# A change to a kernel

A Trainium2 kernel in raw Bass. Each change is traced through the code before it is run; then its result is given, and at the end why.

## The inputs

From the reference program:

~~~python
D_MODEL = 2048
BATCH = 1
SEQ = 256
DEPTH = 1
PLE_DIM = 256
HGRN_HEADS = 8
HGRN_HEAD_DIM = 128
HGRN_WIDTH = HGRN_HEADS * HGRN_HEAD_DIM
HGRN_CHUNK = 64
MOBA_HEADS = 8
MOBA_HEAD_DIM = 128
MOBA_WIDTH = MOBA_HEADS * MOBA_HEAD_DIM
MOBA_BLOCK = 256
MOBA_TOPK = 3
MOBA_QBLOCK = 64
ROPE_THETA = 10000.0
N_GROUPS = 4
EXPERTS_PER_GROUP = 8
N_EXPERTS = N_GROUPS * EXPERTS_PER_GROUP
TOPK_IN_GROUP = 2
D_EXPERT = 512
MOE_ROW_BLOCK = 128
IN_COLS = 4 * HGRN_WIDTH + 3 * MOBA_WIDTH + 2 * D_MODEL
EPS = 1e-6
NEG_INF = -1e30
kernel_name = "hybrid_hgrn2_moba_hmoe_block"
_drawn_inputs = setup_inputs
def setup_inputs(seed: int = 0) -> dict:
    key = jax.random.key(seed)
    ks = jax.random.split(key, 20)
    f32 = jnp.float32
    nrm = lambda k, shape, s: jax.random.normal(k, shape, f32) * s
    gain = lambda k, shape: 1.0 + 0.02 * jax.random.normal(k, shape, f32)
    return {
        "x": nrm(ks[0], (BATCH, SEQ, D_MODEL), 1.0),
        "p": nrm(ks[1], (DEPTH, BATCH, SEQ, PLE_DIM), 1.0),
        "norm_mix_g": gain(ks[2], (DEPTH, D_MODEL)),
        "w_in": nrm(ks[3], (DEPTH, D_MODEL, IN_COLS), D_MODEL ** -0.5),
        "hgrn_lb_raw": nrm(ks[4], (DEPTH + 1, HGRN_WIDTH), 0.5),
        "hgrn_norm_g": gain(ks[5], (DEPTH, HGRN_HEAD_DIM)),
        "w_up_hgrn": nrm(ks[6], (DEPTH, HGRN_WIDTH, D_MODEL), HGRN_WIDTH ** -0.5),
        "w_up_moba": nrm(ks[7], (DEPTH, MOBA_WIDTH, D_MODEL), MOBA_WIDTH ** -0.5),
        "w_out": nrm(ks[8], (DEPTH, D_MODEL, D_MODEL), D_MODEL ** -0.5),
        "norm_ffn_g": gain(ks[9], (DEPTH, D_MODEL)),
        "w_router_group": nrm(ks[10], (DEPTH, D_MODEL, N_GROUPS), D_MODEL ** -0.5),
        "w_router_expert": nrm(ks[11], (DEPTH, D_MODEL, N_EXPERTS), D_MODEL ** -0.5),
        "w_exp_gate": nrm(ks[12], (DEPTH, N_EXPERTS, D_MODEL, D_EXPERT), D_MODEL ** -0.5),
        "w_exp_up": nrm(ks[13], (DEPTH, N_EXPERTS, D_MODEL, D_EXPERT), D_MODEL ** -0.5),
        "w_exp_down": nrm(ks[14], (DEPTH, N_EXPERTS, D_EXPERT, D_MODEL), D_EXPERT ** -0.5),
        "norm_ple_g": gain(ks[15], (DEPTH, D_MODEL)),
        "w_ple_gate": nrm(ks[16], (DEPTH, D_MODEL, D_MODEL), D_MODEL ** -0.5),
        "w_ple_proj": nrm(ks[17], (DEPTH, PLE_DIM, D_MODEL), PLE_DIM ** -0.5),
        "norm_final_g": gain(ks[18], (D_MODEL,)),
    }
def setup_inputs(seed=0):
    import zlib
    import numpy as np
    out = dict(_drawn_inputs(seed))
    spreads = {}
    factors = {'hgrn_norm_g': 3.319, 'norm_ple_g': 49.601, 'norm_final_g': 8.09, 'norm_ffn_g': 2.817}
    for name, (base, spread) in spreads.items():
        noise = np.random.default_rng([zlib.crc32(name.encode()), seed]).standard_normal(out[name].shape)
        drawn = base * np.exp(spread * noise) if base else spread * noise
        out[name] = __import__('jax').numpy.asarray(drawn.astype(out[name].dtype))
    for name, factor in factors.items():
        out[name] = (out[name] * factor).astype(out[name].dtype)
    return out
~~~

## The kernel

This version passes the check below. Parts that the changes do not touch are left out, as marked.

~~~python
from contextlib import ExitStack
import concourse.bass as bass
import numpy as np
from concourse import mybir
F32 = mybir.dt.float32
F32R = mybir.dt.float32r
I32 = mybir.dt.int32
U8 = mybir.dt.uint8
ALU = mybir.AluOpType
ACT = mybir.ActivationFunctionType
AX = mybir.AxisListType
P = 128
TOK = 256
TT = TOK // P
D = 2048
DC = D // P
HEADS = 8
HW = HEADS * P
EXPERTS, GROUPS = 32, 4
PER_GROUP = EXPERTS // GROUPS
FE = 512
FC = FE // P
SLOTS = 2 * TOK
WIN = 64
PLE = 256
EPS = 1e-6
SCALE = float(P) ** -0.5
RING = 3
HALF = 4096
BITE = 1024
PER_HALF = HALF // BITE
BUFS = 4
MAX_PASSES = EXPERTS + SLOTS // WIN
MAX_PAIRS = MAX_PASSES // 2
TIMES = MAX_PASSES + 2
N_IN, N_UP, N_OUT, N_PLE = 22, 8, 4, 4
IN_BITES, UP_BITES = DC // 2, HEADS // 2
FIRST_UP = N_IN * IN_BITES
FIRST_OUT = FIRST_UP + N_UP * UP_BITES
DENSE = FIRST_OUT + N_OUT * IN_BITES
PASS = 24
PAIR = 2 * PASS
assert DENSE % (PER_HALF * RING) == 0 and PASS % (PER_HALF * RING) == 0
DENSE_HALVES, PLE_HALVES = DENSE // PER_HALF, N_PLE * IN_BITES // PER_HALF
U_HF, U_HI, U_HOG, U_MQ, U_MV, U_GA, U_GB, U_UPH, U_UPM, U_OUT, U_END = (
# ... lines 46 to 51 stand in the diff
AT_FOLD_G, AT_FOLD_U, AT_SELT = 12, 20, 16
AT_GATE_OUT, AT_SILU, AT_UP_OUT, AT_HID, AT_SELT_OUT = 11, 16, 19, 24, 21
AT_Y, AT_COMB = 2, 2
LAG = 3
CONSTS = dict(ident=128, rot=128, cos=256, sin=256, causal=128, before=128, ones=128, zeros=64, desc=8, fold=64, times=42)
LEARNED = dict(g_mix=16, g_ffn=16, g_ple=16, g_hgrn=1, lb_raw=16)
def last_bite(block):
    return block * IN_BITES + IN_BITES - 1 if block < N_IN else (
        FIRST_UP + (block - N_IN + 1) * UP_BITES - 1 if block < N_IN + N_UP
        else FIRST_OUT + (block - N_IN - N_UP + 1) * IN_BITES - 1)
def at_rotate(k):
    return last_bite(U_MQ // 2 + k // 2) + 4 + 2 * (k % 2)
def block_ending(g):
    for block in range(N_IN + N_UP + N_OUT):
        if last_bite(block) == g:
            return block
    return None
def columns(table):
    out, at = {}, 0
    for name, n in table.items():
        out[name] = (at, at + n)
        at += n
    return out, at
CONST_AT, N_CONST = columns(CONSTS)
LEARNED_AT, N_LEARNED = columns(LEARNED)
def build_layer(nc, x, pt, halves, ple_proj, learned, router, consts, iota_row, masks, w_gate, w_up,
                w_down, g_final, out):
    projected = nc.dram_tensor("projected", [TT, P, D], F32).ap()
    gate_v = w_gate.rearrange("e (p j) f -> e p (j f)", p=P).rearrange("e p (two f) -> two e p f", two=2)
    up_v = w_up.rearrange("e (p j) f -> e p (j f)", p=P).rearrange("e p (two f) -> two e p f", two=2)
    down_v = w_down.rearrange("e (two c p) d -> two e p c d", two=2, p=P)
    with ExitStack() as ctx:
        def sb(name, shape, dt=F32):
            return ctx.enter_context(nc.sbuf_tensor(name, shape, dt))
        def sem(name):
            return ctx.enter_context(nc.semaphore(name))
# ... lines 88 to 102 left out
        stat = sb("stat", [P, 192])
# ... lines 104 to 132 left out
        XW = SLOTS + WIN
# ... lines 134 to 149 left out
        sel = over("sel", work_at, SLOTS, TT * SLOTS)[:, :].rearrange("p (t s) -> p t s", t=TT)
# ... lines 151 to 156 left out
        iota = work[:, 0:SLOTS]
# ... lines 158 to 171 left out
        EXPERT_OF, SLOT_OF, OFF_OF, PASSES, PAIRS = 0, TIMES, 2 * TIMES, 3 * TIMES, 3 * TIMES + 1
# ... lines 173 to 185 left out
        names = ("sq_done ms_ready root_ready h_ready hT_bank hT_hi_out hT_out rot_ready roped "
                 "fk_sig lvl_ready lvl_done off_copied o_ready osq_done oms_ready oroot_ready on_ready oT_ready "
                 "oh_hi_out oh_done s_ready mx_ready exp_done pn_ready pT_ready pT_out pv_ready om_out om_hi_out "
                 "om_done lb_exp lb_max sum_ready merged_hi_out merged_ready x_again router_in logits_ready "
                 "gexp_in gexp_out wexp_in wexp_out onehot_ready counts_ready sel_ready big_filled "
                 "big_act big_dve padded tab_ready win_hi_out win_ready cols_ready pair_ready selT_ready selT_out gu_out folded "
# ... lines 192 to 194 left out
        block = ctx.enter_context(nc.Block())
# ... lines 196 to 212 left out
        @block.sync
        def _(sp):
# ... lines 215 to 277 left out
            sp.wait_ge(s["win_ready"], passes + 2)
# ... lines 279 to 293 left out
        @block.gpsimd
        def _(pool):
# ... lines 296 to 305 left out
                pool.wait_ge(s["merged_hi_out"], i + 1)
                tt(lo, part, hi.bitcast(F32), ALU.subtract).then_inc(s["merged_ready"], 1)
            def window(a, slot, hi_count):
                src = xg_T[:, :, bass.ds(slot, WIN)]
                copy(win[a][:, :, 0:WIN], src).then_inc(s["win_hi_out"], 1)
                pool.wait_ge(s["win_hi_out"], hi_count)
                tt(wait_taker, ident[0:1, 0:1], ident[0:1, 0:1], ALU.mult).then_inc(s["win_hi_out"], 1)
                tt(win[a][:, :, WIN:P], src, win[a][:, :, 0:WIN].bitcast(F32), ALU.subtract)\
                    .then_inc(s["win_ready"], 1)
            pool.wait_ge(s["h_split"], 4)
            tt(h_lo[:, :], h_tok, h_hi[:, :].bitcast(F32), ALU.subtract).then_inc(s["h_lo_ready"], 1)
            pool.wait_ge(s["big_act"], DC)
            nc.gpsimd.memset(xg_T[:, :, SLOTS:XW], 0.0).then_inc(s["padded"], 1)
            for a in range(2):
                other = rows_of[1 - a]
                nc.gpsimd.memset(hid_hi[a][:, :, other].bitcast(F32), 0.0).then_inc(s["padded"], 1)
                nc.gpsimd.memset(hid_lo[a][:, :, other].bitcast(F32), 0.0).then_inc(s["padded"], 1)
            pool.wait_ge(s["padded"], 5)
            def index(first, n, top):
                return pool.value_load(tab[0:1, bass.ds(n + first, 1)], min_val=0, max_val=top)
            def pair_part(n, count, turned=None):
                slots = [index(SLOT_OF + a, n, SLOTS) for a in range(2)]
                offs = [index(OFF_OF + a, n, WIN) for a in range(2)]
                if turned is not None:
                    pool.wait_ge(s["selT_ready"], turned)
                for a in range(2):
                    copy(sel_cols[:, :, rows_of[a]], selw[:, :, bass.ds(slots[a], WIN)]).then_inc(s["cols_ready"], 1)
                for a in range(2):
                    copy(own[:, rows_of[a]], steps[:, bass.ds(offs[a], WIN)]).then_inc(s["cols_ready"], 1)
                pool.wait_ge(s["cols_ready"], count)
# ... lines 336 to 343 stand in the diff
                for a in range(2):
                    slot = index(SLOT_OF + a + 2, m * 2, SLOTS)
                    pool.wait_ge(bite_used, start + (at[a] + GU))
                    window(a, slot, m * 4 + (2 * a + 3))
                pair_part(m * 2 + 2, m * 4 + 8, m + 1)
            next_pair(0, DENSE, FIRST_AT)
            with pool.Fori(1, pairs) as m:
                next_pair(m, pair_start(m), PAIR_AT)
        @block.scalar
        def _(act):
            count = [0]
            def then(ins):
                count[0] += 1
                ins.then_inc(act_step, 1)
                act.wait_ge(act_step, count[0])
            def squares(n, into, src):
                for t in range(TT):
                    if n == 0:
                        act.wait_ge(x_in[t], 16)
                    nc.scalar.activation(into[:, t * D:(t + 1) * D], src[t], ACT.Square,
                                         accum_out=stat[:, 2 * n + t:2 * n + t + 1]).then_inc(s["sq_done"], 1)
            def root_table():
                nc.scalar.activation(stat[:, 190:191], stat[:, 8:9], ACT.Sqrt)
            def part_squares(v):
                c, t = v // 2, v % 2
                w = slice(512 * c, 512 * (c + 1))
                nc.scalar.activation(squares_of[t][:, w], x_t[t][:, w], ACT.Square,
                                     accum_out=stat[:, 16 + 4 * t + c:17 + 4 * t + c]).then_inc(s["sq_done"], 1)
            def root(n):
                act.wait_ge(s["ms_ready"], n + 1)
                nc.scalar.activation(stat[:, 8 + 2 * n:10 + 2 * n], stat[:, 8 + 2 * n:10 + 2 * n],
# ... lines 375 to 403 left out
            lb = stat[:, 32:48]
# ... lines 405 to 425 left out
                    nc.scalar.activation(mv_tok[:, t * HW + 512 * c:t * HW + 512 * (c + 1)], bank[:, :],
                                         ACT.Copy).then_inc(free, 1)
                elif u < U_UPH:
                    if u == U_GA:
                        act.wait_ge(s["lvl_done"], LEVELS)
                        act.wait_ge(s["off_copied"], 1)
                    if u == U_GB:
                        act.wait_ge(s["s_ready"], 2)
                    dst, base = (gate_a, U_GA) if u < U_GB else (gate_b, U_GB)
                    w = slice(512 * (u - base), 512 * (u - base + 1))
                    nc.scalar.activation(dst[:, w], bank[:, :], ACT.Sigmoid).then_inc(free, 1)
            def softmax(r):
                act.wait_ge(s["mx_ready"], r + 1)
                sm = xtok[:, 1536 * r:1536 * (r + 1)].rearrange("p (h s) -> p h s", h=4)
                for h in range(4):
                    for t, (a, b) in enumerate(((0, 128), (128, 384))):
                        k = 4 * t + h
                        nc.scalar.activation(sm[:, h, a:b], sm[:, h, a:b], ACT.Exp,
                                             bias=stat[:, 112 + k:113 + k], scale=SCALE,
                                             accum_out=stat[:, 120 + k:121 + k]).then_inc(s["exp_done"], 1)
            for g in range(LAG, DENSE + LAG):
                if g >= BUFS:
                    hi_dense(g)
                block = block_ending(g - LAG)
                if block is not None and block < U_UPH // 2:
                    evacuate(2 * block)
                    evacuate(2 * block + 1)
                if block == U_END // 2 - 1:
                    root_table()
                if block is not None and block >= U_OUT // 2:
# ... lines 456 to 462 stand in the diff
                    act.wait_ge(s["lvl_done"], LEVELS)
                    nc.scalar.activation(sc_off, big[:, 0:1024].rearrange("p (h t) -> p h t", h=HEADS),
                                         ACT.Copy).then_inc(s["off_copied"], 1)
                if g == AT_O + LAG:
                    act.wait_ge(s["o_ready"], 1)
                    act.wait_ge(s["roped"], 8)
                    nc.scalar.activation(work[:, :], big[:, :], ACT.Square).then_inc(s["osq_done"], 1)
                if g == AT_O + LAG + 2:
                    act.wait_ge(s["oms_ready"], 1)
                    nc.scalar.activation(stat[:, 48:64], stat[:, 48:64], ACT.Sqrt).then_inc(s["oroot_ready"], 1)
                if g == AT_OT + LAG:
                    act.wait_ge(s["oT_ready"], 1)
                    act.wait_ge(s["lvl_done"], LEVELS)
                    nc.scalar.activation(oh_hi[:, :], big[:, :], ACT.Copy, scale=learnt("g_hgrn"))\
                      .then_inc(s["oh_hi_out"], 1)
                for r, at in enumerate(AT_ATT):
                    if g == at + LAG + 2:
                        softmax(r)
                    if g == at + 20:
                        act.wait_ge(s["pv_ready"], r + 1)
                        nc.scalar.activation(work[:, 1024 * r:1024 * (r + 1)], mid[:, :], ACT.Copy)\
                          .then_inc(s["om_out"], 1)
            root(1)
            def projected_out(v):
                act.wait_ge(s["proj_done"], v + 1)
                if v >= 4:
                    act.wait_ge(proj_saved[v % 4], 16)
                nc.scalar.activation(stage[:, v % 4, :], proj_bank(v), ACT.Copy).then_inc(s["proj_out"], 1)
            projected_out(0)
            projected_out(1)
            act.wait_ge(s["h_ready"], 2 * TT)
            for t in range(TT):
                w = slice(t * D, (t + 1) * D)
                for dst in (h_hi, h_tok):
                    nc.scalar.activation(dst[:, w], x_t[t], ACT.Copy, scale=stat[:, 10 + t:11 + t])\
# ... lines 498 to 509 left out
            for j in range(DC):
# ... lines 511 to 514 left out
                nc.scalar.activation(xg_T[:, j, 0:SLOTS], big[:, 512 * (j % 4):512 * (j % 4 + 1)], ACT.Copy,
# ... lines 516 to 538 left out
            for b in range(LAG, PAIR - DOWN + LAG):
# ... lines 540 to 543 left out
            with act.Fori(1, pairs) as m:
                for b in range(LAG, PAIR + LAG):
# ... lines 546 to 551 left out
            for b in range(LAG, DOWN + LAG + 1):
                hi_later(pairs, b)
                if b == LAG:
# ... lines 555 to 557 left out
            act.wait_ge(s["win_ready"], pairs * 2 + 2)
# ... lines 559 to 569 left out
            for b in range(LAG + 1, N_PLE * IN_BITES + LAG):
                if b < N_PLE * IN_BITES:
                    hi_later(pairs, DOWN + b)
                if (b - LAG) % IN_BITES == 1 and b - LAG > IN_BITES:
                    part_of_x4((b - LAG) // IN_BITES - 1)
                if (b - LAG) % IN_BITES == IN_BITES - 1:
                    for t in range(TT):
                        v = 2 * ((b - LAG) // IN_BITES) + t
                        if t == 0:
                            act.wait_ge(s["p_first"], v // 2 + 1)
                        else:
                            act.wait_ge(bite_used, pair_start(pairs) + (DOWN + b - LAG + 1))
# ... lines 582 to 589 left out
            nc.scalar.activation(times_g[:, D:2 * D], times_g[:, D:2 * D], ACT.Copy, scale=stat[:, 15:16])\
                .then_inc(s["fin_act"], 1)
        @block.vector
        def _(dve):
            count = [0]
            tt, ts, stt = nc.vector.tensor_tensor, nc.vector.tensor_scalar, nc.vector.scalar_tensor_tensor
            def then(ins):
                count[0] += 1
                ins.then_inc(dve_step, 1)
                dve.wait_ge(dve_step, count[0])
            def factors(n):
                parts = n > 0
                dve.wait_ge(s["sq_done"], 8 * n + 2)
                r = stat[:, 8 + 2 * n:10 + 2 * n]
                if parts:
                    then(nc.vector.tensor_reduce(r, stat[:, 16:24].rearrange("p (t c) -> p t c", t=TT), AX.X, ALU.add))
                ts(r, r if parts else stat[:, 0:2], 1.0 / D, EPS, ALU.mult, ALU.add).then_inc(s["ms_ready"], 1)
                dve.wait_ge(s["root_ready"], n + 1)
                if n == 3:
                    nc.vector.reciprocal(r, r).then_inc(s["r_ready"], 1)
                    dve.wait_ge(s["r_ready"], 1)
                    return r
                then(nc.vector.reciprocal(r, r))
# ... lines 613 to 616 left out
            def turned(n, gain):
                for j in range(DC):
                    dve.wait_ge(s["hT_bank"], DC * n + 2 * (j // 2) + 2)
                    q = (j // 2 % 4) * 512 + 256 * (j % 2)
                    ts(hT[:, j, :], big[:, q:q + 256], gain[:, j:j + 1], None, ALU.mult)\
                        .then_inc(s["big_dve"], 1)
            def turned_lo(k, gain):
                for j in range(DC):
                    dve.wait_ge(s["hT_hi_out"], DC * k + 2 * (j // 2) + 2)
                    q = (j // 2 % 4) * 512 + 256 * (j % 2)
                    stt(hT_lo[:, j, :], big[:, q:q + 256], gain[:, j:j + 1], hT_hi[:, j, :].bitcast(F32),
                        ALU.mult, ALU.subtract).then_inc(s["hT_out"], 1)
                    if k == 0 and j in (3, 7):
                        lo_dense(j // 2 - 1)
                        lo_dense(j // 2)
            def lo(slot, quarter, buf, ready):
                at = slice(BITE * buf, BITE * (buf + 1))
                dve.wait_ge(hi_ready, ready)
                tt(bite_lo[:, at], ring[slot][:, BITE * quarter:BITE * (quarter + 1)], bite_hi[:, at].bitcast(F32),
                   ALU.subtract).then_inc(lo_ready, 1)
            def lo_dense(g):
                lo(g // PER_HALF % RING, g % PER_HALF, g % BUFS, g + 1)
            def lo_later(m, b):
                slot, quarter, buf, _, number = later(m, b)
                lo(slot, quarter, buf, number + 1)
            factors(0)
            turned_lo(0, learnt("g_mix"))
            dve.wait_ge(masks_in, 16)
            then(nc.vector.tensor_copy(mask[:, :, :], work[:, 0:7 * P].rearrange("p (n t) -> p n t", n=7)))
            lb = stat[:, 32:48]
            raw = learnt("lb_raw")
# ... lines 648 to 659 stand in the diff
                for h in range(2 * (u - U_HF), 2 * (u - U_HF) + 2):
                    w = slice(TOK * h, TOK * (h + 1))
                    ts(f_T[:, w], f_T[:, w], lbc[:, h:h + 1], lbv[:, h:h + 1], ALU.mult, ALU.add)
                    ins = ts(k_T[:, w], k_T[:, w], lbc[:, h:h + 1], None, ALU.mult)
                then(ins)
            def rope(k):
                raw_u = (mq_T, mk_T)[k // 4][:, 512 * (k % 4):512 * (k % 4 + 1)].rearrange("p (h t) -> p h t", h=2)
                tmp = work[:, 0:512].rearrange("p (h t) -> p h t", h=2)
                wide = lambda n: const(n).unsqueeze(1).broadcast_to([P, 2, TOK])
                dve.wait_ge(s["rot_ready"], k + 1)
                rot_ps = mid[:, 0:512].rearrange("p (h t) -> p h t", h=2)
                then(tt(tmp, rot_ps, wide("sin"), ALU.mult))
                then(tt(raw_u, raw_u, wide("cos"), ALU.mult))
                ins = tt(raw_u, raw_u, tmp, ALU.add)
                ins.then_inc(s["roped"], 1)
                dve.wait_ge(s["roped"], k + 1)
            def level(n):
                dve.wait_ge(s["lvl_done"], n + 1)
                sc = xtok[:, 0:2048].rearrange("p (m t) -> p m t", m=16)
                ps = big[:, :].rearrange("p (m t) -> p m t", m=16)
                if n == 0:
                    then(tt(sc, ps, ident.unsqueeze(1).broadcast_to([P, 16, P]), ALU.mult))
                    tt(q_T, q_T, f_T, ALU.mult).then_inc(s["lvl_ready"], 1)
                    dve.wait_ge(s["lvl_ready"], n + 2)
                    return
                if n < LEVELS - 1:
                    L = 1 << (n - 1)
                    then(nc.vector.copy_predicated(sc, mask[:, n - 1, :].unsqueeze(1).broadcast_to([P, 16, P]), ps))
                    m = HEADS * TOK // (2 * L)
                    two = lambda ap: ap.rearrange("p (m two l) -> p m two l", m=m, two=2)
# ... lines 690 to 696 left out
                    ts(stat[:, 188:189], lbv[:, 0:1], 1.0, None, ALU.mult).then_inc(s["lvl_ready"], 1)
            def hgrn_mean():
                dve.wait_ge(s["osq_done"], 1)
                r = stat[:, 48:64]
                then(nc.vector.tensor_reduce(r, work[:, :].rearrange("p (m v) -> p m v", m=16), AX.X, ALU.add))
                ts(r, r, 1.0 / P, EPS, ALU.mult, ALU.add).then_inc(s["oms_ready"], 1)
            def hgrn_norm():
                r = stat[:, 48:64]
                dve.wait_ge(s["oroot_ready"], 1)
                then(nc.vector.reciprocal(r, r))
# ... lines 707 to 710 left out
            def scores(r):
# ... lines 712 to 715 left out
                tt(sm[:, :, 0:3:2, :], ps[:, :, 0:3:2, :], bias, ALU.add)
                then(nc.vector.tensor_copy(sm[:, :, 1, :], ps[:, :, 1, :]))
                flat = xtok[:, 1536 * r:1536 * (r + 1)].rearrange("p (h s) -> p h s", h=4)
                mx = stat[:, 112:120]
# ... lines 720 to 722 left out
            def probabilities(r):
                flat = xtok[:, 1536 * r:1536 * (r + 1)].rearrange("p (h s) -> p h s", h=4)
                dve.wait_ge(s["exp_done"], 8 * (r + 1))
                rs = stat[:, 120:128]
                then(nc.vector.reciprocal(rs, rs))
                then(tt(flat[:, :, 0:128], flat[:, :, 0:128], rs[:, 0:4].unsqueeze(2).broadcast_to([P, 4, 128]), ALU.mult))
                tt(flat[:, :, 128:384], flat[:, :, 128:384], rs[:, 4:8].unsqueeze(2).broadcast_to([P, 4, 256]),
                   ALU.mult).then_inc(s["pn_ready"], 1)
            def probs_out(r):
                dve.wait_ge(s["pT_ready"], r + 1)
                if r:
                    dve.wait_ge(s["pv_ready"], r)
                nc.vector.tensor_copy(probs_T.rearrange("p (h s) -> p h s", h=4),
                                      big[:, :].rearrange("p (h s) -> p h s", h=4)[:, :, 0:384])\
                    .then_inc(s["pT_out"], 1)
            def gated(u):
                unit_stands(dve, u)
                if u == U_UPH:
                    dve.wait_ge(bank_free[1], U_UPH // 2)
                    dve.wait_ge(bank_free[0], U_UPH // 2)
                w = slice(512 * ((u - U_UPH) % 8), 512 * ((u - U_UPH) % 8 + 1))
                gate = gate_a if u < U_UPM else gate_b
                tt(gate[:, w], gate[:, w], acc[u % 2][:, :], ALU.mult).then_inc(bank_free[u % 2], 1)
                dve.wait_ge(bank_free[u % 2], u // 2 + 1)
                if u >= U_UPM:
                    tt(gate_a[:, w], gate_a[:, w], gate_b[:, w], ALU.add).then_inc(s["sum_ready"], 1)
            def added(u):
                if u == U_OUT:
                    dve.wait_ge(s["x_again"], 16 * TT)
                unit_stands(dve, u)
                c, t = (u - U_OUT) // 2, (u - U_OUT) % 2
                xs = x_t[t][:, 512 * c:512 * (c + 1)]
# ... lines 755 to 760 stand in the diff
                    forget(2 * block + 1)
                    if block == U_HI // 2 - 1:
                        ts(stat[:, 188:189], lbv[:, 0:1], 1.0, None, ALU.mult).then_inc(s["lvl_ready"], 1)
                n, rest = divmod(g - LAG - AT_LEVEL, LEVEL_STEP)
                if rest == 0 and 0 <= n < LEVELS - 1:
                    level(n)
                for k in range(U_MV - U_MQ):
                    if g == at_rotate(k) + 2:
                        rope(k)
                if g == AT_O + LAG + 1:
                    hgrn_mean()
                if g == AT_O + LAG + 3:
                    hgrn_norm()
                if g == AT_OT + LAG + 1:
                    dve.wait_ge(s["oh_hi_out"], 1)
                    stt(oh_lo[:, :], big[:, :], learnt("g_hgrn"), oh_hi[:, :].bitcast(F32), ALU.mult,
                        ALU.subtract).then_inc(s["oh_done"], 1)
                for r, at in enumerate(AT_ATT):
                    if g == at + LAG:
                        scores(r)
                    if g == at + LAG + 5:
                        probabilities(r)
                    if g == at + 14:
                        probs_out(r)
                block = block_ending(g - LAG + 1)
                if block is not None and block >= U_UPH // 2:
                    for u in (2 * block, 2 * block + 1):
                        gated(u) if u < U_OUT else added(u)
            factors(1)
            turned(1, learnt("g_ffn"))
# ... lines 791 to 809 left out
            then(nc.vector.tensor_reduce(pg, ge, AX.X, ALU.add))
            then(nc.vector.reciprocal(pg, pg))
# ... lines 812 to 817 left out
            for t in range(TT):
                then(nc.vector.tensor_reduce(e8[:, t, :], prod[:, t].rearrange("p g i -> p i g"), AX.X, ALU.add))
# ... lines 820 to 823 left out
            then(stt(e8b, oh[0], -1e30, e8, ALU.mult, ALU.add))
# ... lines 825 to 829 left out
            then(ts(w_k[0], we, 1.0, None, ALU.add))
            then(nc.vector.reciprocal(w_k[0], w_k[0]))
# ... lines 832 to 840 left out
            tt(both, OH[0], OH[1], ALU.add).then_inc(s["onehot_ready"], 1)
# ... lines 842 to 845 left out
            then(nc.vector.tensor_tensor_scan(incl, ones[:, 0:EXPERTS], cnt, 0.0, ALU.mult, ALU.add))
            then(tt(slot0, incl, cnt, ALU.subtract))
            then(tt(pos, mid[:, 288:352].rearrange("p (t e) -> p t e", t=TT),
                    slot0.unsqueeze(1).broadcast_to([P, TT, EXPERTS]), ALU.add))
            slot_k = [rt[:, 608 + 2 * k:610 + 2 * k] for k in range(2)]
            tmp = rt[:, 612:676].rearrange("p (t e) -> p t e", t=TT)
            for k in range(2):
                then(tt(tmp, pos, OH[k], ALU.mult))
                then(nc.vector.tensor_reduce(slot_k[k], tmp, AX.X, ALU.add))
# ... lines 855 to 857 left out
            for t in range(TT):
                then(ts(sel[:, t, :], iota, at[t][0], None, ALU.is_equal))
                stt(sel[:, t, :], iota, at[t][1], sel[:, t, :].bitcast(F32), ALU.is_equal, ALU.add)\
                    .then_inc(s["sel_ready"], 1)
            npass, many = rt[:, 676:708], rt[:, 708:740]
            then(ts(npass, cnt, float(WIN), 1.0, ALU.is_gt, ALU.add))
            for m in range(2, TOK // WIN):
                then(stt(npass, cnt, float(WIN * m), npass, ALU.is_gt, ALU.add))
            then(nc.vector.tensor_tensor_scan(many, ones[:, 0:EXPERTS], npass, 0.0, ALU.mult, ALU.add))
            then(tt(npass, many, npass, ALU.subtract))
            a_e, d_e = rt[:, 740:772], rt[:, 772:804]
            then(stt(a_e, npass, -float(WIN), slot0, ALU.mult, ALU.add))
# ... lines 870 to 875 left out
            then(nc.vector.tensor_reduce(e_of, table, AX.X, ALU.add))
            then(ts(e_of, e_of, -1.0, None, ALU.add))
            then(tt(table_2, table, row(cnt), ALU.mult))
            then(nc.vector.tensor_reduce(o_of, table_2, AX.X, ALU.add))
            then(tt(table, table, row(d_e), ALU.mult))
            then(nc.vector.tensor_reduce(s_of, table, AX.X, ALU.add))
            then(stt(s_of, times, float(WIN), s_of, ALU.mult, ALU.add))
            then(tt(o_of, s_of, o_of, ALU.subtract))
            then(ts(o_of, o_of, float(WIN), 0.0, ALU.add, ALU.max))
            then(ts(o_of, o_of, float(WIN), None, ALU.min))
            then(ts(s_of, s_of, float(SLOTS), None, ALU.min))
            then(nc.vector.tensor_copy(tab[0:1, EXPERT_OF:EXPERT_OF + TIMES], e_of))
            then(nc.vector.tensor_copy(tab[0:1, SLOT_OF:SLOT_OF + TIMES], s_of))
            then(nc.vector.tensor_copy(tab[0:1, OFF_OF:OFF_OF + TIMES], o_of))
            then(ts(e_of, times, 2.0, many[0:1, EXPERTS - 1:EXPERTS], ALU.mult, ALU.is_lt))
            then(nc.vector.tensor_reduce(rt[0:1, 936:937], e_of, AX.X, ALU.add))
# ... lines 892 to 894 left out
            dve.wait_ge(s["win0_hi"], 1)
            tt(win[0][:, :, WIN:P], xg_T[:, :, 0:WIN], win[0][:, :, 0:WIN].bitcast(F32), ALU.subtract)\
                .then_inc(s["win_ready"], 1)
            silu_v = silu_g.rearrange("p (c s) -> p c s", c=FC)
            hid_v = hid.rearrange("p (c s) -> p c s", c=FC)
            up_T = mid[:, 512:512 + FC * WIN].rearrange("p (c s) -> p c s", c=FC)
            def hidden(m, a):
                dve.wait_ge(s["folded"], m * 4 + (2 * a + 2))
                dve.wait_ge(s["silu_done"], m * 2 + (a + 1))
                tt(hid_hi[a][:, :, rows_of[a]], silu_v, up_T, ALU.mult).then_inc(s["hid_hi_out"], 1)
                tt(hid_v, silu_v, up_T, ALU.mult).then_inc(s["hid_hi_out"], 1)
                dve.wait_ge(s["hid_hi_out"], m * 4 + (2 * a + 2))
                tt(hid_lo[a][:, :, rows_of[a]], hid_v, hid_hi[a][:, :, rows_of[a]].bitcast(F32),
                   ALU.subtract).then_inc(s["hid_ready"], 1)
            def rows_out(stands):
                dve.wait_ge(bite_used, stands)
                for k in range(2, 4):
                    nc.vector.tensor_copy(y_sb[:, 512 * k:512 * (k + 1)], big[:, 512 * k:512 * (k + 1)])\
                        .then_inc(s["big_dve"], 1)
            def add(m, v):
                dve.wait_ge(s["big_filled"], m * 8 + (DC + v - 7))
                xs = x_t[v % 2][:, 512 * (v // 2):512 * (v // 2 + 1)]
                tt(xs, xs, big[:, 512 * (v % 4):512 * (v % 4 + 1)], ALU.add).then_inc(s["big_dve"], 1)
            def weights_by_slot():
                dve.wait_ge(s["big_act"], DC)
                then(nc.vector.memset(selw[:, :, SLOTS:XW], 0.0))
                for t in range(TT):
                    then(ts(selw[:, t, 0:SLOTS], iota, at[t][0], wt[t][0], ALU.is_equal, ALU.mult))
                    then(ts(sel_cols_2, iota, at[t][1], wt[t][1], ALU.is_equal, ALU.mult))
                    tt(selw[:, t, 0:SLOTS], selw[:, t, 0:SLOTS], sel_cols_2, ALU.add)\
# ... lines 925 to 931 stand in the diff
                        hidden(0, a)
            dve.wait_ge(s["tab_ready"], 1)
            pairs = dve.value_load(tab[0:1, PAIRS:PAIRS + 1], min_val=EXPERTS // 2, max_val=MAX_PAIRS)
            with dve.Fori(1, pairs) as m:
                for b in range(LAG, PAIR + LAG):
                    lo_later(m, b)
                    for a in range(2):
                        if b == PAIR_AT[a] + AT_HID:
                            hidden(m, a)
                    if b == PASS + AT_Y:
                        rows_out(pair_start(m) + PASS)
                    if 0 <= b - (PASS + AT_COMB + LAG) < 8:
                        add(m, b - (PASS + AT_COMB + LAG))
            for b in range(LAG, DOWN + LAG + 1):
                lo_later(pairs, b)
                if b == DOWN + AT_Y:
                    rows_out(pair_start(pairs) + DOWN)
            for v in range(8):
                add(pairs, v)
            factors(2)
            turned_lo(1, learnt("g_ple"))
            for b in range(LAG + 1, N_PLE * IN_BITES + LAG):
                if b < N_PLE * IN_BITES:
                    lo_later(pairs, DOWN + b)
                if (b - LAG) % IN_BITES == IN_BITES - 1:
                    for t in range(TT):
                        n = (b - LAG) // IN_BITES
                        v = 2 * n + t
                        dve.wait_ge(s["p_out_act"], v + 1)
                        if v == 0:
# ... lines 962 to 965 left out
                        tt(xs, xs, sig_p[:, v % 2, :], ALU.add).then_inc(s["p_out"], 1)
# ... lines 967 to 975 left out
        @block.tensor
        def _(pe):
            mm = nc.tensor.matmul
            def turn(n, part=(0, DC)):
                if part[0] == 0:
                    if n == 0:
                        for t in range(TT):
                            pe.wait_ge(x_in[t], 16)
                    pe.wait_ge(s["h_ready"], TT * (n + 1))
                out, before = ("big_dve", 0) if n == 1 else ("hT_out", DC * (n // 2))
                for j in range(*part):
                    if j >= 8:
                        pe.wait_ge(s[out], before + 2 * (j // 2) - 6)
                    for t in range(TT):
                        rows = x_t[t].rearrange("p (c j) -> p j c", j=DC)[:, j, :]
                        q = (j // 2 % 4) * 512 + 256 * (j % 2) + P * t
                        ins = mm(big[:, q:q + P], rows, diag[:, t, :], start=True, stop=True)
                    ins.then_inc(s["hT_bank"], 1)
                    if n == 1 and j % 2 and j > 4:
                        logits(j - 5)
                        logits(j - 4)
# ... lines 997 to 1098 left out
            turn(0, (0, 8))
            g = 0
            for block in range(N_IN + N_UP + N_OUT):
                up = N_IN <= block < N_IN + N_UP
                if block < N_IN:
                    x_hi, x_lo = hT_hi, hT_lo
                elif up:
                    hgrn = block < N_IN + N_UP // 2
                    x_hi, x_lo = [by_head(v[:, :]) for v in ((oh_hi, oh_lo) if hgrn else (om_hi, om_lo))]
                    pe.wait_ge(s["oh_done" if hgrn else "om_done"], 1)
                else:
                    x_hi, x_lo = merged_hi, merged_lo
                tokens_out = block in (4, 5, 6, 7, 12, 13) or block >= N_IN + N_UP
                bites = UP_BITES if up else IN_BITES
                for i in range(bites):
                    pe.wait_ge(lo_ready, g + 1)
                    if block == 0:
                        pe.wait_ge(s["hT_out"], 2 * i + 2)
                    if block == N_IN + N_UP:
                        pe.wait_ge(s["merged_ready"], i + 1)
                    for half in range(2):
                        u = 2 * block + half
                        if i == 0:
                            open_bank(u)
                        for n in range(2):
                            k = 2 * i + n
                            first, last = k == 0, k == 2 * bites - 1
                            if tokens_out:
                                w_hi, w_lo = bite(g % BUFS, n)
                                toks = slice(P * half, P * (half + 1))
                                ins = products(acc[half][:, :], x_hi[:, k, toks], x_lo[:, k, toks], w_hi, w_lo,
                                               first, last)
                            else:
                                for c in range(2):
                                    w_hi, w_lo = bite(g % BUFS, n, 2 * half + c)
                                    ins = products(acc[half][:, TOK * c:TOK * (c + 1)], w_hi, w_lo,
                                                   x_hi[:, k, :], x_lo[:, k, :], first and c == 0, last and c == 0, c == 1)
                        if half:
# ... lines 1137 to 1144 stand in the diff
            assert g == DENSE
            def project(v):
                if v == 2:
                    for b in range(2):
                        pe.wait_ge(bank_free[b], U_END // 2)
                if v >= 4:
                    pe.wait_ge(s["proj_out"], v - 1)
                for k in range(2):
                    ins = mm(proj_bank(v), p_T[:, k, P * (v % 2):P * (v % 2 + 1)],
                             proj_sb[:, k, 512 * (v // 2):512 * (v // 2 + 1)], start=k == 0, stop=k == 1)
                ins.then_inc(s["proj_done"], 1)
            pe.wait_ge(s["proj_in"], 32)
            project(0)
            project(1)
            pe.wait_ge(s["router_in"], 16)
            pe.wait_ge(s["proj_out"], 2)
            turn(1)
            for j in range(DC - 4, DC):
                logits(j)
            for v in range(2, 6):
                project(v)
            pe.wait_ge(s["onehot_ready"], 1)
            both = rt[:, 384:448].rearrange("p (t e) -> p t e", t=TT)
            before = const("before")
            mm(mid[:, 256:288], ones, both[:, 0, :], start=True, stop=False)
            mm(mid[:, 256:288], ones, both[:, 1, :], start=False, stop=True)
            mm(mid[:, 288:320], before, both[:, 0, :], start=True, stop=True)
            mm(mid[:, 320:352], before, both[:, 1, :], start=True, stop=False)
            mm(mid[:, 320:352], ones, both[:, 0, :], start=False, stop=True).then_inc(s["counts_ready"], 1)
            project(6)
# ... lines 1175 to 1215 left out
            def pair(m, start, at, first):
                for a in range(2):
                    for q in range(GU if first and a == 0 else PASS):
                        if q == 0:
                            pe.wait_ge(s["win_ready"], m * 2 + (a + 1))
# ... lines 1221 to 1251 left out
                        if a == 1 and not first and 0 <= q - AT_COMB < 8:
                            combine(m, q - AT_COMB)
            pair(0, DENSE, FIRST_AT, True)
            pe.wait_ge(s["tab_ready"], 1)
            pairs = pe.value_load(tab[0:1, PAIRS:PAIRS + 1], min_val=EXPERTS // 2, max_val=MAX_PAIRS)
            with pe.Fori(1, pairs) as m:
                pair(m, pair_start(m), PAIR_AT, False)
            pe.wait_ge(s["hid_ready"], pairs * 2)
            for b in range(DOWN):
                pe.wait_ge(lo_ready, pair_start(pairs) + (b + 1))
                down(1, b, b % BUFS)
                if b == 0:
                    turn_weights(pairs)
            for v in range(8):
                combine(pairs, v)
            pe.wait_ge(s["big_dve"], pairs * 10 + BIG_DVE)
            turn(2, (0, 8))
            for b in range(N_PLE * IN_BITES):
                i, k2 = b // IN_BITES, 2 * (b % IN_BITES)
                if i == 0:
                    pe.wait_ge(s["hT_out"], DC + k2 + 2)
                pe.wait_ge(lo_ready, pair_start(pairs) + (DOWN + b + 1))
                for t in range(TT):
                    for n in range(2):
                        k = k2 + n
                        if b >= 2 * IN_BITES and k == 0:
                            pe.wait_ge(s["p_out_act"], 2 * i + t - 3)
                        w_hi, w_lo = bite(b % BUFS, n)
                        ins = products(p_bank(2 * i + t), hT_hi[:, k, P * t:P * (t + 1)],
                                       hT_lo[:, k, P * t:P * (t + 1)], w_hi, w_lo, k == 0, k == DC - 1)
                    if t:
# ... lines 1283 to 1290 stand in the diff
    ang = np.arange(TOK, dtype=np.float32)[None, :] * inv.astype(np.float32)[:, None]
    cos = np.concatenate([np.cos(ang), np.cos(ang)], 0)
    sin = np.concatenate([np.sin(ang), np.sin(ang)], 0)
    rot = np.zeros((P, P), np.float32)
    for d in range(half):
        rot[d + half, d] = -1.0
        rot[d, d + half] = 1.0
    i = np.arange(P)
    parts = dict(ident=np.eye(P), rot=rot, cos=cos, sin=sin,
                 causal=np.where(i[None, :] <= i[:, None], 0.0, -1e30),
                 before=(i[:, None] < i[None, :]), ones=np.ones((P, P)),
                 desc=np.tile(np.arange(8, 0, -1), (P, 1)),
                 fold=np.concatenate([np.eye(WIN), np.eye(WIN)], 0),
                 times=np.tile(np.arange(TIMES), (P, 1)), zeros=np.zeros((P, 64)))
    consts = np.concatenate([np.asarray(parts[n], np.float32) for n in CONSTS], 1)
    masks = np.zeros((P, 7, P), np.float32)
    for n in range(7):
        span = i >> n
        masks[:, n, :] = (span[:, None] % 2 == 0) & (span[None, :] == span[:, None] + 1)
    return np.ascontiguousarray(consts), masks.reshape(P, 7 * P), np.arange(SLOTS, dtype=np.float32)[None, :]
def kernel(x, p, norm_mix_g, w_in, hgrn_lb_raw, hgrn_norm_g, w_up_hgrn, w_up_moba, w_out, norm_ffn_g,
           w_router_group, w_router_expert, w_exp_gate, w_exp_up, w_exp_down, norm_ple_g, w_ple_gate,
           w_ple_proj, norm_final_g):
    import concourse.bacc as bacc
    from concourse.bass_utils import run_bass_kernel_spmd
    a = np.asarray
    split = lambda w, n: a(w).reshape(P, 2, 8, n, 512).transpose(3, 1, 0, 2, 4).reshape(2 * n, P, HALF)
    plain = lambda w, k, n: a(w).reshape(k, 8, P, n, 512).transpose(3, 0, 2, 1, 4).reshape(k * n, P, HALF)
    halves = np.concatenate([split(w_in[0], N_IN), plain(w_up_hgrn[0], 1, 4), plain(w_up_moba[0], 1, 4),
                             plain(w_out[0], 2, N_OUT), split(w_ple_gate[0], N_PLE)], 0)
# ... lines 1321 to 1340 left out
~~~

## The check

Each version is built for the chip and then run in the instruction-level simulator with its race detector on. The run must end, and the outputs must be finite and agree with the reference within bounds. A version can fail by a data race, a semaphore race, a deadlock, NaN or inf, wrong values, a read of memory that it has not written, or a refusal by the build. The simulator fills memory that was never written with NaN and refuses most reads of bytes that still belong to an earlier tile.

## Change 1, to the kernel above

~~~diff
--- before.py
+++ after.py
@@ -46,6 +46,7 @@
     4, 8, 12, 16, 24, 28, 36, 44, 52, 60, 68)
 LEVELS = 9
 AT_LEVEL, LEVEL_STEP = 36, 6
+AT_BOUND = 8
 AT_O, AT_OT, AT_ATT = 104, 114, (122, 144)
 GU, DOWN = 16, 8
 FIRST_AT, PAIR_AT = (0, GU), (0, PASS)
@@ -336,8 +337,8 @@
                 tt(sel_pair, sel_cols, own.unsqueeze(1).broadcast_to([P, TT, P]), ALU.mult)\
                     .then_inc(s["pair_ready"], 1)
             pool.wait_ge(s["tab_ready"], 1)
+            window(1, index(SLOT_OF + 1, 0, SLOTS), 1)
             pool.wait_ge(s["sel_ready"], 2 * TT)
-            window(1, index(SLOT_OF + 1, 0, SLOTS), 1)
             pair_part(0, 4)
             pairs = pool.value_load(tab[0:1, PAIRS:PAIRS + 1], min_val=EXPERTS // 2, max_val=MAX_PAIRS)
             def next_pair(m, start, at):
@@ -456,7 +457,7 @@
                     for u in (2 * block, 2 * block + 1):
                         act.wait_ge(bank_free[u % 2], u // 2 + 1)
                         part_squares(u - U_OUT)
-                if g == LAG:
+                if g == AT_BOUND:
                     act.wait_ge(s["lb_max"], 1)
                     nc.scalar.activation(lb, lb, ACT.Exp).then_inc(s["lb_exp"], 1)
                 if g == AT_LEVEL + LEVEL_STEP * (LEVELS - 1) + LAG:
@@ -648,12 +649,13 @@
             then(tt(stat[:, 64:72], raw[:, 0:8], raw[:, 8:16], ALU.max))
             then(tt(lb[:, 0:8], raw[:, 0:8], stat[:, 64:72], ALU.subtract))
             tt(lb[:, 8:16], raw[:, 8:16], stat[:, 64:72], ALU.subtract).then_inc(s["lb_max"], 1)
-            dve.wait_ge(s["lb_exp"], 1)
-            then(tt(stat[:, 64:72], lb[:, 0:8], lb[:, 8:16], ALU.add))
-            then(nc.vector.reciprocal(stat[:, 64:72], stat[:, 64:72]))
-            then(tt(stat[:, 72:80], lb[:, 0:8], stat[:, 64:72], ALU.mult))
-            then(tt(stat[:, 80:88], lb[:, 8:16], stat[:, 64:72], ALU.mult))
             lbv, lbc = stat[:, 72:80], stat[:, 80:88]
+            def bound():
+                dve.wait_ge(s["lb_exp"], 1)
+                then(tt(stat[:, 64:72], lb[:, 0:8], lb[:, 8:16], ALU.add))
+                then(nc.vector.reciprocal(stat[:, 64:72], stat[:, 64:72]))
+                then(tt(stat[:, 72:80], lb[:, 0:8], stat[:, 64:72], ALU.mult))
+                then(tt(stat[:, 80:88], lb[:, 8:16], stat[:, 64:72], ALU.mult))
             def forget(u):
                 dve.wait_ge(s["fk_sig"], u - U_HF + 1)
                 dve.wait_ge(bank_free[u % 2], u // 2 + 1)
@@ -755,6 +757,8 @@
                 tt(xs, xs, acc[u % 2][:, :], ALU.add).then_inc(bank_free[u % 2], 1)
             for g in range(LAG + 1, DENSE + LAG):
                 lo_dense(g)
+                if g == AT_BOUND:
+                    bound()
                 block = block_ending(g - LAG)
                 if block is not None and U_HF // 2 <= block < U_HI // 2:
                     forget(2 * block)
@@ -925,7 +929,7 @@
                         .then_inc(s["sel_ready"], 1)
             for b in range(LAG, PAIR - DOWN + LAG):
                 lo_dense(DENSE + b)
-                if b == LAG + 2:
+                if b == 20:
                     weights_by_slot()
                 for a in range(2):
                     if b == FIRST_AT[a] + AT_HID:
@@ -1137,8 +1141,8 @@
                             ins.then_inc(bite_used, 1)
                         elif last:
                             ins.then_inc(first_ready, 1)
-                    if block == 0 and i < 4:
-                        turn(0, (2 * i + 8, 2 * i + 10))
+                    if block == 0 and i < 2:
+                        turn(0, (4 * i + 8, 4 * i + 12))
                     if block < N_IN:
                         extras(g)
                     g += 1
@@ -1283,8 +1287,8 @@
                         ins.then_inc(bite_used, 1)
                     elif k == DC - 1:
                         ins.then_inc(s["p_first"], 1)
-                if b < 4:
-                    turn(2, (2 * b + 8, 2 * b + 10))
+                if b < 2:
+                    turn(2, (4 * b + 8, 4 * b + 12))
 def shape_constants():
     half = P // 2
     inv = 10000.0 ** (-np.arange(half, dtype=np.float32) / half)
~~~

### Trace

1. The hunks in order.
- Constant `AT_BOUND = 8`: a loop index on Scalar and Vector.
- Pool: `window(1, ...)` moves above `pool.wait_ge(s["sel_ready"], 2 * TT)`. It touches `xg_T`, `win[1]`, `win_hi_out`, `win_ready`.
- Scalar: the `Exp` on `stat[:, 32:48]` moves from g = 3 to g = 8; semaphores `lb_max`, `lb_exp`.
- Vector: the bound arithmetic on `stat[:, 64:88]` becomes `bound()`.
- Vector: `bound()` is called at g = 8, after `lo_dense(8)`.
- Vector: `weights_by_slot()` moves from b = 5 to b = 20; it writes `selw`, `sel_cols_2` and increments `sel_ready`.
- Tensor: `turn(0, ...)` in block 0 goes from four calls of two chunks to two calls of four; `big`, `hT_bank`, `hT_out`.
- Tensor: the same for `turn(2, ...)` in the last phase.

2. Does the bound move leave a reader ahead of its writer? `lbv` and `lbc` are read in `forget`, first for block U_HF // 2 = 4 // 2 = 2, whose last bite is 2*8 + 7 = 23, so at g = 26. `bound()` is issued at g = 8 on the same queue, and each of its ops goes through `then`, which waits for completion. The other reader printed, the `ts(stat[:, 188:189], lbv...)`, comes at block 3, g = 34. Both follow.

3. Could the two engines block each other at g = 8? Vector signals `lb_max` before its loop. Scalar at g = 8 issues `hi_dense(8)` and then waits on `lb_max`, already met. Vector at g = 8 does `lo_dense(8)`, which needs hi_ready 9 from the op Scalar issues before its `Exp`. Then it waits on `lb_exp`. If bite 8's buffer needs bite 4 consumed, that needs lo_ready 5, given at g = 4. There is no cycle. Between g = 4 and g = 8 no block ends (the first is at g = 10), so no printed op there writes `stat[:, 32:48]` or `stat[:, 64:72]`. The new write of `stat[:, 64:72]` follows the old read through `lb_max` then `lb_exp`. The names `lb`, `lbv` and `lbc` exist in the Vector scope.

4. `turn(0, ...)`. At i = 0 it now runs j = 8..11. The waits are 2*(j//2) - 6: 2 for j = 8 and 9, 4 for j = 10 and 11. At i = 1 it runs j = 12..15, waiting for 6 and 8. Are hT_out 5..8 reachable before Tensor moves on? `turned_lo(0)` gives 4, then does `lo_dense(0)` and `lo_dense(1)`, then j = 4..7. Those chunks need hT_bank up to 8, already supplied by `turn(0, (0, 8))`, and bites 0..3 are the first users of four buffers. Tensor's lo_ready waits of 1 and 2 are met by the two bites after j = 3. The hidden Scalar half cannot be traced, but every hT_bank value it could want comes no later than before. Bank reuse: j = 8 and 9 write bank 0 after hT_out 2. Vector produced that count after waiting for hT_hi_out 2, so both readers of bank 0 have finished. The same formula serves banks 1 to 3.

5. `turn(2, ...)`. `before` is 16. At b = 0 the waits are 18 and 20, at b = 1 they are 22 and 24. Vector runs `turned_lo(1)` with no bite inside it, and its first 8 chunks depend only on `turn(2, (0, 8))`. Bites 0..3 of this phase were made low in the loop up to b = DOWN + LAG. hT_out 24 is therefore reachable with no further Tensor work.

6. `weights_by_slot()` at b = 20. Vector reaches it after `lo_dense(DENSE + 20)`. Bite 20 shares its buffer with bite 16, and bite 16 is the first of pass a = 1 (q runs over GU = 16 bites for a = 0). Tensor waits there for win_ready 2, which the Pool window supplies. With the old Pool order this would close a cycle: window after sel_ready 4, sel_ready 4 after b = 20, b = 20 after win_ready 2. The moved `window(1, ...)` breaks it, since it now needs only `tab_ready`. The layout of `selw` and `sel_cols_2` and the exact place of the pair's weight turn are left out, so aliasing at the later time cannot be judged.

7. Inputs of the moved window. `src = xg_T[:, :, bass.ds(slot, WIN)]`. Pool has waited for big_act DC and padded 5, and the slot is read after `tab_ready`. win_hi_out starts at 0: the copy makes 1, the wait is for 1. Inside the window, the subtract follows the copy through that wait. The data for `win[1]` is sound as far as printed.

8. What went with the old wait? `win_ready` has two writers in this phase. Vector: `tt(win[0][:, :, WIN:P], ...).then_inc(s["win_ready"], 1)`, after `dve.wait_ge(s["win0_hi"], 1)`. Pool: the last op of `window(1, ...)`. Tensor waits for `m * 2 + (a + 1)`, which is 1 for a = 0 and means that `win[0]` stands.
In the old order Pool waited for sel_ready 4. Two of those increments come from `weights_by_slot()`, issued on Vector after the `win[0]` subtract and after ops whose `dve_step` completion was waited for. Vector's queue is strict FIFO, so Vector's increment preceded Pool's.

9. Does `tab_ready` order them now? Vector increments it somewhere after the table arithmetic. All lines between `dve.wait_ge(s["win0_hi"], 1)` and `dve.wait_ge(s["tab_ready"], 1)` are visible and none increments it, so the increment is in the three lines left out just before the `win0_hi` wait. It therefore precedes the `win[0]` subtract. After `tab_ready` Pool does a value load, a copy, a small multiply and a subtract, with no wait on anything that follows Vector's subtract. Vector meanwhile may sit on `win0_hi`. Nothing printed orders Pool's +1 against Vector's +1.

10. The consequence by values. Schedule A: Vector first, win_ready goes 0, 1, 2 as meant. Schedule B: Pool first, win_ready is 1 while `win[0][:, :, WIN:P]` is unwritten. Tensor at a = 0, q = 0 passes its wait and reads that half. By lengths, Vector's single subtract usually wins over Pool's copy and subtract; the Trainium skill ("GPSIMD Engine Reference") puts Pool at about half Vector's rate on two-input ops. The numbers would probably be right in one run, but the wait for 1 can be met by either increment. The later waits for 2 need both and are unaffected.

11. Ranking. The turn hunks, the bound move and the later weights close on printed waits. The unordered pair of increments on `win_ready` exists on every schedule and is met at Tensor's first `win_ready` wait of pair 0. The same gap leaves the read of `win[0]` unordered, so a data race is the second candidate. The forecast is that the race detector reports a semaphore race on `win_ready`.

Verdict before the run: it fails with a semaphore race (chance of passing: 10 in 100).

### Result

The version failed with a semaphore race.

~~~text
SemaphoreRace: Pool (I-472) increments semaphore 171:win_ready from 1 to 2 and is not ordered after PE (I-9598)'s wait for it >= 1, which can be met by DVE (I-3281) (incremented it to 1) and also by this update: on hardware the wait may pass after either.
~~~

## Trying a fix

Step 9 found this fault: Pool (I-472), the last op of `window(1, ...)`, takes `win_ready` from 1 to 2 unordered after PE (I-9598)'s wait for 1 or the increment by DVE (I-3281). The repair tried here orders Pool's increment after DVE's without waiting for `weights_by_slot()`.

~~~diff
--- before.py
+++ after.py
@@ -338,4 +338,5 @@
                     .then_inc(s["pair_ready"], 1)
             pool.wait_ge(s["tab_ready"], 1)
+            pool.wait_ge(s["win_ready"], 1)
             window(1, index(SLOT_OF + 1, 0, SLOTS), 1)
             pool.wait_ge(s["sel_ready"], 2 * TT)
~~~

Only Vector's `win[0]` subtract can meet Pool's new wait, so Pool's increment follows the one that Tensor counts. Vector gives it before its bite loop, so `weights_by_slot()` at b = 20 closes no cycle as far as printed. No count changes. The remaining risk is that `sel_cols_2` or `iota`, whose full layout is left out, shares bytes with something live at b = 20. That lowers the odds moderately. Chance of passing: 77 in 100.

The patched version passed the check.

The run confirms that Pool's wait for 1 closes the reported race and that `weights_by_slot()` at b = 20 brought up no second fault; the patched version was not run on a chip. The patch cures the fault. It gives up the overlap of Pool's copy into `win[1]` with Vector's subtract into `win[0]`, and keeps every hunk. The hunks pass together; no run tested one alone.

## Why change 1 failed

The message names only order after the wait. The rule is that an increment which a wait for at least a count did not count is safe when it is ordered after the wait, or after the increments that the wait counted. It races when it is ordered after neither and the wait can also be met by it in place of those it counted.

In the passing kernel `sel_ready` 4 needed the two increments of `weights_by_slot()`, issued on Vector at b = 5. The `lo_dense` calls at b = 4 and b = 5 before it likely also depended on Tensor having passed its wait, since they reuse the buffers of bites 0 and 1 of the pair; `hi_dense` is not printed. The moved `window(1, ...)` waits only for `tab_ready`, which as far as printed gives neither order.

On a chip, if Pool came first, Tensor could read the low half of `win[0]` before it is written; the code permits that, and the schedule was not run.

The trace in hindsight. Steps 8 to 10 decided it. Step 2 counts one other printed reader of `lbv`, but `level` holds the same `ts(stat[:, 188:189], lbv[:, 0:1], ...)` line a second time; it is called only from g = 39, so the step's conclusion stands. Step 8 gives only the order of the two increments; the message words the fault as missing order after Tensor's wait, but the patched version adds only the order of the increments and passed, so that order was enough. Step 9 places the `tab_ready` increment in left-out lines by elimination. Step 10's remark on which engine usually wins is a guess, though the reported run had Vector first. The pass of the patched version, which keeps the other hunks, settles the doubts left in steps 4 and 6 for the simulator. Step 11 overstates when it says that the turn hunks and the later weights close on printed waits: steps 4 and 6 had left the Scalar half and the aliasing open. The data race of step 11 has the same cause and is gone there, since Pool can no longer raise the count to 1.

To carry over. When a producer is moved above a wait and shares a counting semaphore with another engine, check whether that wait also fixed whose increment comes first, or put the producer's increment after the wait for the lower count. That wait may be meant for one producer, but either increment can meet it; one of the two orders is enough.
